# A change to a kernel

A Trainium2 kernel in raw Bass. Each change is traced through the code before it is run; then its result is given, and at the end why.

## The inputs

From the reference program:

~~~python
D_MODEL = 1024
BATCH = 1
SEQ = 256
DEPTH = 2
HEAD_DIM = 64
ATTN_SCALE = HEAD_DIM ** -0.5
ROPE_THETA = 10000.0
Q_BLOCK = 128
NEG_INF = -1e30
NORM_EPS = 1e-6
A_HEADS = D_MODEL // (4 * HEAD_DIM)
A_KV_HEADS = max(1, A_HEADS // 2)
A_WINDOW = 128
B_HEADS = D_MODEL // (4 * HEAD_DIM)
B_KV_HEADS = 1
CMP_STRIDE = 16
CMP_LEN = 2 * CMP_STRIDE
CMP_HIDDEN = 4 * HEAD_DIM
SLC_LEN = 64
SLC_TOPK = 16
NSA_WINDOW = 512
SLC_FORCED_SCORE = 1e9
C_HEAD_DIM = 128
C_HEADS = D_MODEL // (2 * C_HEAD_DIM)
CONV_WIDTH = 4
GDN_CHUNK = 64
D_FF_RAW = -(-8 * D_MODEL // 3)
D_FF = -(-D_FF_RAW // 256) * 256
A_Q = A_HEADS * HEAD_DIM
A_KV = A_KV_HEADS * HEAD_DIM
B_Q = B_HEADS * HEAD_DIM
B_KV = B_KV_HEADS * HEAD_DIM
B_GATES = 3 * B_HEADS
C_QK = C_HEADS * C_HEAD_DIM
MIX_WIDTH = A_Q + B_Q + C_QK
IN_SPLITS = (A_Q, A_KV, A_KV, B_Q, B_KV, B_KV, B_KV, B_KV, B_KV, B_KV, B_GATES, 3 * C_QK, C_QK, C_HEADS, C_HEADS)
IN_WIDTH = sum(IN_SPLITS)
N_HEADS = 16
A_HEADS_2 = 8
def setup_inputs(seed=0):
    out = dict(first_inputs(seed))
    for name, value in second_inputs(seed + 1).items():
        if name != "x":
            out[name + "_2"] = value
    return out
def setup_inputs(seed=0):
    import zlib
    import numpy as np
    out = dict(_drawn_inputs(seed))
    spreads = {}
    factors = {'attn_sinks': 5.828,
     'cmp_pe_k': 8.0,
     'cmp_pe_v': 3.861,
     'idx_k_norm_2': 3.211,
     'ffn_norm_2': 2.752,
     'conv_b_2': 2.769,
     'final_norm_2': 2.835}
    for name, (base, spread) in spreads.items():
        noise = np.random.default_rng([zlib.crc32(name.encode()), seed]).standard_normal(out[name].shape)
        drawn = base * np.exp(spread * noise) if base else spread * noise
        out[name] = jnp.asarray(drawn.astype(out[name].dtype))
    for name, factor in factors.items():
        out[name] = (out[name] * factor).astype(out[name].dtype)
    return out
~~~

## The kernel

This version passes the check below. Parts that the changes do not touch are left out, as marked.

~~~python
import concourse.bass as bass
from concourse import mybir
from contextlib import ExitStack
F32 = mybir.dt.float32
F32R = mybir.dt.float32r
ALU = mybir.AluOpType
ACT = mybir.ActivationFunctionType
AX = mybir.AxisListType
P = 128
S = 256
QT = S // P
D = 1024
# ... lines 13 to 16 left out
DFF = 2816
FT = DFF // P
CH = 512
# ... lines 20 to 51 left out
class Chain:
    def __init__(self, eng, sem):
        self.eng, self.sem, self.n = eng, sem, 0
    def mark(self, ins):
        self.n += 1
        ins.then_inc(self.sem, 1)
    def wait(self):
        self.eng.wait_ge(self.sem, self.n)
    def __call__(self, ins):
        self.mark(ins)
        self.wait()
def hybrid_then_mixture(nc, xT, c, vec1, vec2, consts, dist, table, ada, w_mix, w_tok, w_cmp, w_out, w_gu, w_dn,
# ... lines 64 to 103 left out
    for l in range(L1):
# ... lines 105 to 111 left out
        phase(f"dn{l}", DOWN, FT * P // 2)
# ... lines 113 to 117 left out
    phase("down0", DOWN, FT * P // 2)
# ... lines 119 to 121 left out
    phase("down1", DOWN, FT * P // 2)
    ada_at.extend([None] * 2)
    ada_alone = [m for m in range(ADA) if ada_at[m] is None]
    on_pe = [m for m in range(ADA) if ada_at[m] is not None]
    def halves_before(m):
        return 6 * (m // ADA_L) + m % ADA_L - ADA_FIRST
    def ada_bank(m):
        return m + 2
    late = [u for l in range(L1) for u in range(phases[f"out{l}"]["u0"], phases[f"out{l}"]["u0"] + AHEAD)]
    norm_input = [None, "out0", "dn0", "out1", "dn1", None, "o0", "down0", "o1", "down1"]
    in_place = 4
    late_norms = ("dn1", "down0")
    added = [n for n in range(len(norm_input)) if norm_input[n] in ("out0", "out1", "o0", "o1", "down1")]
    own_gap = [n for n in range(len(norm_input)) if n not in (4, 5, 7)]
    sq_before = [sum(5 if i in added else 4 for i in own_gap if i < n) for n in range(len(norm_input))]
    split_norms = [n for n in range(len(norm_input) - 1) if n != in_place]
    norm_end = [KT * (n + 1 - (n >= in_place)) for n in range(len(norm_input))]
    ctx = ExitStack()
    with ctx:
        def sb(name, shape):
            return ctx.enter_context(nc.sbuf_tensor(name, shape, F32))
        def sem(name):
            return ctx.enter_context(nc.semaphore(name))
        first_byte = (nc.sbuf_base + 31) // 32 * 32
        ring = sb("ring", [P, SLOTS, KT * CH])
        h = sb("h", [P, KT, S])
        mix = sb("mix", [P, KT, S])
        lg = sb("lg", [P, DEPTH, NG, S])
        arena = sb("arena", [P, 23104])
        sizes = dict(ring=4 * SLOTS * KT * CH, h=4 * KT * S, mix=4 * KT * S, lg=4 * DEPTH * NG * S)
        x = sb("x", [P, KT, S])
        v1 = sb("v1", [P, L1, V1W])
        v2 = sb("v2", [P, 2, V2W])
        cn = sb("cn", [P, CNW])
        c_in = sb("c_in", [P, KT])
        c_silu = sb("c_silu", [P, KT])
        c_wide = sb("c_wide", [P, KT, 32])
        table_sb = sb("table_sb", [33, 16])
        mod = sb("mod", [P, L1, 48])
        gain = sb("gain", [P, L1, 2, KT])
        std = sb("std", [P, S])
        rstd = sb("rstd", [P, S])
        sg = sb("sg", [P, 2, S])
        small = sb("small", [P, 176])
        pT = sb("pT", [P, 2, QT, NG * P])
        negm = sb("negm", [P, DEPTH, NG])
        sums = sb("sums", [P, DEPTH, NG])
        esink = sb("esink", [P, DEPTH, NG])
        rec = sb("rec", [P, DEPTH, NG])
        kcT = sb("kcT", [P, N_CMP])
        vc = sb("vc", [N_CMP, HD])
        hid = sb("hid", [P, 2, 2, N_CMP])
        def split_part(name, place, skip, *shape):
            at = first_byte
            for n, size in sizes.items():
                if n == place:
                    break
                at += size
            return nc.alloc_sbuf_tensor_at(name, [P, *shape], F32R, offset=at + 4 * skip)
        w_lo = split_part("w_lo", "ring", 0, SLOTS, KT * CH)
        h_lo = split_part("h_lo", "h", 0, KT, S)
        mix_lo = split_part("mix_lo", "mix", 0, KT, S)
        hi_T = split_part("hi_T", "lg", 0, KT, S)
        w_hi = split_part("w_hi", "arena", 6656, AHEAD, HALF)
# ... lines 186 to 191 stand in the diff
                size *= n
            flat = arena[:, at:at + size]
            if len(shape) == 1:
                return flat
            if len(shape) == 2:
                return flat.rearrange("p (a b) -> p a b", a=shape[0])
            return flat.rearrange("p (a b c) -> p a b c", a=shape[0], b=shape[1])
        conv_in = view(0, 12, S + 3)
        conv = view(3108, 12, S)
        kn = view(0, NCH, GD)
        kb = view(1024, NCH, GD)
        vb = view(2048, NCH, GD)
        qn = view(3072, NCH, GD)
        kbg = view(4096, GH, GD)
        qd = view(4608, GH, GD)
        kd = view(5120, GH, GD)
        act_T = view(0, FT, S)
        cv = view(FT * S, 2, 2, S)
        kbqT = view(6656, NCH, 2, GD)
        knT = view(8704, NCH, GD)
        qdT = view(0, GH, GD)
        Dm = view(13312, NCH, P)
        MT = view(5632, NCH, P)
        QKT = view(1024, NCH, P)
        MbT = h[:, :, :].rearrange("p (a c) n -> p a (c n)", a=2).rearrange("p a (c n) -> p a c n", c=NCH)
        X = mix[:, 4:8, :].rearrange("p c (a n) -> p (c a) n", a=2)
        cmp_part = view(5632, CH)
        tok = pT[:, :, :, :].rearrange("p a t n -> p a (t n)").rearrange("p a (c n) -> p a c n", c=NCH)
        XT = view(16384, NCH, P)
        T1 = view(17408, NCH, P)
        U = view(3072, NCH, GD)
        wT = view(512, GH, P)
        st = view(12800, GH, GD)
        z = view(19456, QT, GH * GD)
        tokp = view(20480, QT, TOKW)
        gB = view(13312, NCH, P)
        sq_tok = view(17408, NCH, GD)
        o_n = view(15360, NCH, GD)
        raw = view(21056, 8, S)
        dist_sb = view(21056, 2, BIAS_W)[0:33]
        tab_rows = view(21824, 2, BIAS_W)[0:16]
        rot = view(14336, 7, S)
        xpe = view(16384, 2, CMP_PAIRS * 32).rearrange("p a (k n) -> p a k n", k=CMP_PAIRS)
        tmp = sg
        acc = view(18432, 2, CH)
        ada_late = view(19008, KT, CH)
        late_sums = pT[:, :, 0, :]
        qk2 = view(0, 25, S)
        vv2 = view(12800, QT, 1024)
        bias2 = view(14912, 2, 16, S)
        lg_odd = view(14912, DEPTH, NG * S).rearrange("p a (s n) -> p a s n", s=NG)
        wi = view(6400, QT, 16)
        wi_rows = pT[0:16, 0, 0, 0:S]
        max8 = view(6432, 8)
        rel = mix[:, :, :].rearrange("p (a s) n -> p a s n", a=2)
        lg_even = view(19008, DEPTH, NG * S).rearrange("p a (s n) -> p a s n", s=NG)
        score, selm, work = view(22080, QT, S), view(22592, QT, S), sg
        bank = ctx.enter_context(nc.psum_tensor("bank", [P, 8, 512], F32))
        late_squares = mix[:, :, :].rearrange("p (a b) n -> p a (b n)", a=4)
        SQ_SLOT = (0, 1, 2, 1, 2, 1, 3, 2)
        r_first = sg[:, 1, :]
# ... lines 253 to 372 left out
        def stage(name, us, logits_at=None):
            stages[name] = (len(units), len(units) + len(us))
            for i, U in enumerate(us):
                U["b"] = (i - len(us)) % DEPTH
                U["lg"] = (lg if logits_at is None else logits_at)[:, U["b"]]
                U["bank"] = 4 if logits_at is None else 2
            units.extend(us)
        LO, HI = slice(0, HD), slice(HD, P)
        def hybrid_units(l):
            us = []
            for qt in range(QT):
                qs, w = slice(qt * P, qt * P + P), P * (qt + 1)
                rows = [(0, LO), (1, LO), (0, HI), (1, HI)]
                us.append(dict(
# ... lines 387 to 390 left out
                    start=True, end=True, qs=qs, mix_at=0, gate=None))
            heads = [(0, LO), (1, LO), (0, HI), (1, HI)]
            def both(v):
                return [[(0, 2, LO, 0, v), (2, 4, HI, 0, v)]]
            for qt in range(QT):
# ... lines 396 to 400 left out
                us.append(dict(
                    q=[raw[r, 3 + t, qs] for t, r in heads], k=[kcT[r, :] for _, r in heads], w=N_CMP,
                    bias=over(cm, NG), valid=over(cval, NG), sink=None, gate=gates[0],
                    pv=both(lambda kt: vc[:, :]), start=True, end=False, qs=qs, mix_at=2))
                us.append(dict(
                    q=[rot[r, 3 + t, qs] for t, r in heads],
                    k=[rot[r, 5 if r is LO else 6, 0:w] for _, r in heads], w=w,
                    bias=causal, sink=None, gate=gates[1],
                    pv=both(lambda kt: tokp[:, kt, 2 * HD:3 * HD]), start=False, end=False, qs=qs, mix_at=2))
                us.append(dict(
                    q=[rot[r, 3 + t, qs] for t, r in heads],
                    k=[rot[r, 6 if r is LO else 5, 0:w] for _, r in heads], w=w,
                    bias=causal, sink=None, gate=gates[2],
                    pv=both(lambda kt: tokp[:, kt, 3 * HD:4 * HD]), start=False, end=True, qs=qs, mix_at=2))
            return us
        def biased_units(q0, k0, v0, groups, bset, g0, sel, step=2):
            us = []
            for g in range(groups):
                for qt in range(QT):
# ... lines 420 to 422 left out
                    us.append(dict(
                        q=[qk2[r, q0 + step * g + t, qs] for t, r in rows],
                        k=[qk2[r, k0 + step * g + t, 0:w] for t, r in rows], w=w,
                        bias=bias2[:, bset, NG * (g0 + g):NG * (g0 + g) + NG, S - w:S], sink=None, gate=None,
# ... lines 427 to 443 left out
        def skewed(a):
            return bass.AP(tensor=bias_wide.tensor, offset=a * 16 * P * BIAS_W + P - 1,
# ... lines 446 to 448 left out
        def _(sp):
# ... lines 450 to 455 left out
            def load_phase(name, src, per_chunk, size):
# ... lines 457 to 461 left out
                if turns > 1:
                    with sp.Fori(0, turns) as i:
                        for j in range(SLOTS):
                            sp.wait_ge(gemm_ready, i * (SLOTS * per_chunk) + e0 + per_chunk * (j + 1))
                            sp.dma_start(ring[:, (n0 + j) % SLOTS, 0:size].rearrange("p (a n) -> p a n", a=1),
                                         src[bass.ds(i * SLOTS + SLOTS + j, 1)].rearrange("a p n -> p a n"))\
# ... lines 468 to 476 left out
            for l in range(L1):
# ... lines 478 to 508 left out
                if l == 0:
                    sp.dma_start(v2[:, :, :], vec2).then_inc(vec2_in, 16)
                    sp.wait_ge(tab_out, 16)
                    sp.dma_start(bias_wide, bass.AP(tensor=bias_dram.tensor, offset=0,
                                                    ap=[[BIAS_W, 32], [0, P], [1, BIAS_W]])).then_inc(wide_out, 16)
                load_phase(f"gu{l}", w_gu[l], 4, full)
                load_phase(f"dn{l}", w_dn[l], 2, FT * P)
# ... lines 516 to 525 left out
            load_phase("down0", w_dn2[0], 2, FT * P)
# ... lines 527 to 529 left out
            load_phase("down1", w_dn2[1], 2, FT * P)
# ... lines 531 to 535 left out
        def _(pe):
# ... lines 537 to 553 left out
            def three(out, w_parts, x_parts, start, stop):
                (wh, wl), (xh, xl) = w_parts, x_parts
                nc.tensor.matmul(out, wh, xh, start=start, stop=False)
                nc.tensor.matmul(out, wh, xl, start=False, stop=False)
                return nc.tensor.matmul(out, wl, xh, start=False, stop=stop)
            def channel_tile(out, w, col, src, k0=0, ks=KT, width=P):
                (wh, wl), (xh, xl) = w, src
                for k in range(ks):
                    last = three(out, (wh[:, k, col:col + width], wl[:, k, col:col + width]),
# ... lines 563 to 568 left out
            def first_tiles(w, src, ready):
                (wh, wl), (xh, xl) = w, src
                for k in range(KT):
                    ready(k)
                    for m in range(2):
                        cs = slice(m * P, m * P + P)
                        last = three(bank[:, m, 0:S], (wh[:, k, cs], wl[:, k, cs]), (xh[:, k, :], xl[:, k, :]),
# ... lines 576 to 578 left out
            def token_tile(out, w, lo, hi, src, qt, k0=0, ks=KT):
                (wh, wl), (xh, xl) = w, src
                qs = slice(qt * P, qt * P + P)
                for k in range(ks):
                    last = three(out, (xh[:, k0 + k, qs], xl[:, k0 + k, qs]), (wh[:, k, lo:hi], wl[:, k, lo:hi]),
# ... lines 584 to 647 left out
            def modulations(m0, m1):
                for m in range(m0, m1):
                    pe.wait_ge(acc_ready, m + 1)
                    for t in range(4):
                        at = MOD_COL + 4 * m + t
                        if ada_at[m] is not None:
# ... lines 654 to 659 left out
            def scores(u):
                U = units[u]
# ... lines 662 to 670 left out
                    last = nc.tensor.matmul(bank[:, U["bank"] + s // 2, (s % 2) * S:(s % 2) * S + U["w"]],
                                            U["q"][s], U["k"][s], start=True, stop=True)
# ... lines 673 to 684 left out
            def values(u):
                U = units[u]
# ... lines 687 to 857 left out
                    last = nc.tensor.matmul(bank[:, 0, i * P:i * P + P], wT[:, i, :], st[:, i, :], start=True, stop=True)
                last.then_inc(ws_ready, 1)
                pe.wait_ge(vnew_ready, l + 1)
                for i in range(GH):
                    nc.tensor.matmul(bank[:, 2, i * P:i * P + P], qdT[:, i, :], st[:, i, :], start=True, stop=False)
                    last = nc.tensor.matmul(bank[:, 2, i * P:i * P + P], QKT[:, GH + i, :], U[:, GH + i, :],
                                            start=False, stop=True)
                last.then_inc(o_ready, 1)
                for cc in range(2):
                    pe.wait_ge(on_ready, 2 * l + cc + 1)
                    group(l, 13 + cc, [o_n[:, GH * cc + i, :] for i in range(GH)])
                    pe.wait_ge(mix_ready, 3 * l + 2 * cc + 1)
                    for half in range(2):
                        out_half(l, half, 4 * cc, 4 * cc + 4)
                for half in range(2, 4):
                    out_half(l, half, 0, KT)
            def out_half(l, half, k0, k1):
                ph = phases[f"out{l}"]
                half_in(ph["u0"] + half)
                wh, wl = split_half(ph["u0"] + half, CH // 2)
                for m in range(2):
                    cs = slice(m * P, m * P + P)
                    if 2 * half + m == KT - 1:
                        pe.wait_ge(gemm_freed, ph["t0"] + 1)
                    for k in range(k0, k1):
                        last = three(bank[:, MIXED_BANKS[2 * half + m], 0:S], (wh[:, k, cs], wl[:, k, cs]),
                                     (hi_T[:, k, :], mix_lo[:, k, :]), k == 0, k == KT - 1)
                    if k1 == KT:
                        last.then_inc(gemm_ready, 1)
            def up(name, first, m_next=None):
                ph = phases[name]
                u0, t0 = ph["u0"], ph["t0"]
                def one(j, split, free):
                    for part in range(2):
                        pe.wait_ge(w_lo_ready, split + part)
                        w = split_half(u0 + 2 * j + part, CH // 2)
                        if j + part == 0:
                            pe.wait_ge(gemm_freed, free + 1)
                            first_tiles(w, (hi_T, h_lo), normalised(first))
                            continue
                        for m in range(2):
                            pe.wait_ge(gemm_freed, free + 2 * part + m)
                            channel_tile(bank[:, 2 * part + m, 0:S], w, m * P, (hi_T, h_lo)).then_inc(gemm_ready, 1)
                turns = 11 // SLOTS
                pe.wait_ge(gemm_freed, t0)
                def turn(first, end):
                    with pe.Fori(first, end) as i:
                        for j in range(SLOTS):
                            one(j, i * (2 * SLOTS) + u0 + 2 * j + 1, i * (4 * SLOTS) + t0 + 4 * j - 3)
                if m_next:
                    turn(0, 2)
                    modulations(m_next - 1, m_next)
                    turn(2, turns)
                else:
                    turn(0, turns)
                for j in range(SLOTS * turns, 11):
                    if m_next and j == SLOTS * turns:
                        modulations(m_next, m_next + 1)
                    one(j, u0 + 2 * j + 1, t0 + 4 * j - 3)
            def down(name, done):
                ph = phases[name]
                def part_sum(j, part):
# ... lines 920 to 929 stand in the diff
                        m = ADA_L + NEXT_ADA.index(j)
                        if m == ADA_L:
                            pe.wait_ge(mod_read, 2)
                        modulations(m, m + NEXT_ADA.count(j))
                pe.wait_ge(hidden_ready, done - 5)
                part_sum(0, 0)
                part_sum(1, 0)
                next_modulation(1)
                pe.wait_ge(hidden_ready, done)
                part_sum(0, 1)
                part_sum(1, 1)
                for j in range(2, KT):
                    next_modulation(j)
                    if j >= 3:
                        pe.wait_ge(gemm_freed, ph["t0"] + j - 2)
                    for part in range(2):
                        part_sum(j, part)
            pe.wait_ge(tables_in, 16 * 2)
            for a in range(2):
                last = nc.tensor.matmul(bank[0:16, a, 0:BIAS_W], table_sb[:, :], dist_sb[:, a, :], start=True, stop=True)
            last.then_inc(tab_ready, 1)
            pe.wait_ge(c_ready, 1)
            ada_dots(0)
            ada_dots(1)
            pe.wait_ge(first_in, 16 * 3)
            norm_sums(0)
            ada_dots(2)
            pe.wait_ge(std_ready, 1)
            modulations(0, ADA_FIRST - 1)
            ada_dots(ADA_FIRST - 1)
            modulations(ADA_FIRST - 1, ADA_FIRST)
            n = 0
            for l in range(L1):
                if l:
                    pe.wait_ge(mod_read, 4)
                    norm_sums(n)
                    stream_on(4)
                pe.wait_ge(tab_copied, 2)
                m = ADA_L * l + ADA_FIRST
                input_columns(l, normalised(norm_end[n] - KT))
                mixing(l)
                norm_sums(n + 1)
                stream_on(4)
                up(f"gu{l}", norm_end[n + 1] - KT, m + 7)
                down(f"dn{l}", 11 * (l + 1))
                n += 2
            def woven_halves(t0, h0):
                def taken(tiles):
                    pe.wait_ge(gemm_freed, t0 + tiles)
                def columns_half(i, j):
                    half_in(h0 + i)
                    w = split_half(h0 + i, CH // 2)
                    for m in range(2):
                        taken(max(j + m - 2, 0))
                        channel_tile(bank[:, WOVEN[(j + m) % 3], 0:S], w, m * P, (hi_T, h_lo)).then_inc(gemm_ready, 1)
                def tokens_half(i, j):
                    part = i % 2
                    half_in(h0 + i)
                    w = split_half(h0 + i, CH // 2)
                    for qt in range(QT):
                        if part == 0:
# ... lines 991 to 996 left out
            def out_part(l, half, k0, k1, tiles=(0, 1)):
                out = phases[f"o{l}"]
                half_in(out["u0"] + half)
                wh, wl = split_half(out["u0"] + half, CH // 2)
                for m in tiles:
# ... lines 1002 to 1005 left out
                    for k in range(k0, k1):
                        last = three(bank[:, OUT_BANKS[j], 0:S], (wh[:, k, cs], wl[:, k, cs]),
# ... lines 1008 to 1213 left out
        def _(act):
            ch = Chain(act, act_chain)
            def norm_squares(n):
                ph = phases[norm_input[n]] if norm_input[n] else None
                for j in range(4):
                    if ph:
                        each = (ph["u1"] - ph["u0"]) // 4
                        ahead = [ph["u0"] + each * j + i + AHEAD for i in range(each)]
# ... lines 1222 to 1237 left out
            def norm_high(n, shift=None):
                for k in range(KT):
                    act.wait_ge(hn_ready, KT * split_norms.index(n) + k + 1)
                    if shift is None:
                        ins = nc.scalar.activation(hi_T[:, k, :], h[:, k, :], ACT.Copy)
                    else:
                        ins = nc.scalar.activation(hi_T[:, k, :], h[:, k, :], ACT.Identity, bias=shift[:, k:k + 1])
                    ins.then_inc(h_hi_ready, 1)
            def high(u, turn=None, late_now=False):
# ... lines 1247 to 1252 left out
                elif part == 0 or u == 1:
                    act.wait_ge(slot_in[slot], arrived if turn is None else turn * 16 + arrived)
                if u >= AHEAD:
                    used = halves[u - AHEAD][3]
                    act.wait_ge(gemm_ready, used if turn is None else turn * (4 * SLOTS) + used)
# ... lines 1258 to 1276 left out
            def exps(u):
# ... lines 1278 to 1282 left out
                if U["sink"] is not None:
# ... lines 1284 to 1427 left out
            def hidden_high(j):
                at = slice(2 * j, 2 * j + 2) if isinstance(j, int) else bass.ds(j * 2, 2)
                nc.scalar.activation(act_hi[:, at, :], act_T[:, at, :], ACT.Copy).then_inc(act_hi_ready, 1)
# ... lines 1431 to 1445 left out
            for l in range(L1):
# ... lines 1447 to 1462 left out
                def gate_chunk(j, turn=None):
                    step = 0 if turn is None else turn * (4 * SLOTS)
                    chunk = j if turn is None else turn * SLOTS + j
# ... lines 1466 to 1625 left out
            for l, woven_layer in enumerate((even_layer, odd_layer)):
# ... lines 1627 to 1633 left out
                def value_chunk(j, turn=None):
                    step = 0 if turn is None else turn * (4 * SLOTS)
                    chunk = j if turn is None else turn * SLOTS + j
# ... lines 1637 to 1639 left out
                    products = (0 if turn is None else turn * (2 * SLOTS)) + FT * l + 2 * j + 1
                    for b in range(2):
                        act.wait_ge(gemm_ready, step + ph["e0"] + 4 * j + 2 * b + 2)
                        act.wait_ge(act_ready, products)
                        for half in range(2):
                            at = 4 * j + 2 * b + half if turn is None else turn * (4 * SLOTS) + 4 * j + 2 * b + half
                            at = slice(at, at + 1) if turn is None else bass.ds(at, 1)
# ... lines 1647 to 1662 left out
        def _(dve):
# ... lines 1664 to 1675 left out
            def normalise(n, scale, shift=None):
# ... lines 1677 to 1680 left out
                for k in range(KT):
                    dve.wait_ge(h_hi_ready, KT * split_norms.index(n) + k + 1)
                    if shift is None:
                        ins = V.tensor_tensor(h_lo[:, k, :], h[:, k, :], hi_T[:, k, :].bitcast(F32), ALU.subtract)
                    else:
                        ins = V.scalar_tensor_tensor(out=h_lo[:, k, :], in0=h[:, k, :], scalar=shift[:, k:k + 1],
                                                     in1=hi_T[:, k, :].bitcast(F32), op0=ALU.add, op1=ALU.subtract)
                    ins.then_inc(h_ready, 1)
                    if k + NORM_AHEAD < KT:
                        normalise_tile(k + NORM_AHEAD, scale, h, hn_ready)
                if norm_input[n]:
                    low(phases[norm_input[n]]["u1"] - 1 + AHEAD)
            def low(u, turn=None, late_now=False):
# ... lines 1694 to 1697 left out
                dve.wait_ge(w_hi_ready, u + 1 if turn is None else turn * (2 * SLOTS) + u + 1)
# ... lines 1699 to 1708 left out
            def hidden_low(j, done):
                dve.wait_ge(act_hi_ready, done)
                at = slice(2 * j, 2 * j + 2) if isinstance(j, int) else bass.ds(j * 2, 2)
                V.tensor_tensor(act_lo[:, at, :], act_T[:, at, :], act_hi[:, at, :].bitcast(F32), ALU.subtract)\
                    .then_inc(hidden_ready, 1)
            def logits(u):
# ... lines 1715 to 1720 left out
                ch(V.scalar_tensor_tensor(out=out, in0=s_ps, scalar=U.get("row_scale", SCALE), in1=U["bias"], op0=ALU.mult, op1=ALU.add))
                if U.get("sel") is not None:
                    ch(V.tensor_tensor(out, out, U["sel"], ALU.add))
                red = V.tensor_reduce(out=negm[:, b, :], in_=out, op=ALU.max, axis=AX.X, negate=True)
                if U["sink"] is not None:
# ... lines 1726 to 1728 left out
                    red = V.tensor_tensor(esink[:, b, :], U["sink"], negm[:, b, :], ALU.add)
                red.then_inc(logits_done, 1)
            def recip(u):
                U, b = units[u], units[u]["b"]
                dve.wait_ge(exps_done, u + 1)
                if U["sink"] is not None:
                    ch(V.tensor_tensor(sums[:, b, :], sums[:, b, :], esink[:, b, :], ALU.add))
                r = V.reciprocal(rec[:, b, :], sums[:, b, :])
                if U["gate"] is not None:
                    ch(r)
                    r = V.tensor_tensor(rec[:, b, :], rec[:, b, :], U["gate"], ALU.mult)
                r.then_inc(rec_ready, 1)
            def evac(u):
                U = units[u]
# ... lines 1743 to 1755 left out
            def gates(l):
                dve.wait_ge(gate_exp, l + 1)
                ch(V.tensor_scalar(small[:, 0:32], small[:, 0:32], 1.0, None, ALU.add))
# ... lines 1759 to 1761 left out
                ch(V.tensor_tensor(ga3, tokp[:, :, A_COL:A_COL + 4], over(vec(l, "dt"), QT), ALU.add))
# ... lines 1763 to 1765 left out
            def log_decays(l):
                dve.wait_ge(g_fun, 4 * l + 2)
                ch(V.tensor_tensor(relu, relu, ga, ALU.add))
# ... lines 1769 to 1801 left out
            def rope(l, t):
# ... lines 1803 to 1806 left out
                V.tensor_tensor(rot[:, t, :], tmp[:, 0, :], tmp[:, 1, :], ALU.add).then_inc(rope_done, 1)
                dve.wait_ge(rope_done, 7 * l + t + 1)
            def blocks(l):
                ch(V.memset(xpe[:, :, :, :], 0.0))
                dve.wait_ge(gemm_freed, phases[f"in{l}"]["t0"] + 8)
                for kv, pe_name in enumerate(("pe_k", "pe_v")):
                    for two, rows in enumerate((LO, HI)):
                        base = raw[rows, 6 + kv, :].rearrange("p (n q a) -> p a q n", q=8, a=2)[:, two]
                        for hf in range(2):
                            last = V.tensor_tensor(
                                xpe[rows, kv, 8 * hf:8 * hf + 8, 0:N_CMP], base[:, :, hf:hf + N_CMP],
                                along(vec(l, pe_name)[rows, 8 * hf:8 * hf + 8], N_CMP), ALU.add)
                    last.then_inc(xpe_ready, 1)
            def convolution(l, part):
                cw = vec(l, "conv").rearrange("p (j t) -> p j t", j=4)
                dve.wait_ge(gemm_freed, phases[f"conv{l}"]["t0"] + 4 * part + 4)
                for tap in range(3):
                    if tap:
                        ch.wait()
                    for t in range(4 * part, 4 * part + 4):
                        ins = V.scalar_tensor_tensor(out=conv[:, t, :], in0=conv_in[:, t, tap:tap + S],
                                                     scalar=cw[:, tap, t:t + 1], in1=conv[:, t, :],
                                                     op0=ALU.mult, op1=ALU.add)
                        if tap == 2 and t % 4 == 3:
                            ins.then_inc(conv_ready, 1)
                        else:
                            ch.mark(ins)
            def input_columns(l):
                u0 = phases[f"conv{l}"]["u0"]
                def lows(i0, i1):
                    for i in range(i0, i1):
                        low(u0 + i)
# ... lines 1839 to 1848 left out
                V.tensor_scalar(ga, ga, 1.0, None, ALU.add).then_inc(g_arg, 1)
# ... lines 1850 to 1867 left out
            def mixing(l):
                u0 = stages[f"hybrid{l}"][0]
                logits(u0)
                for b in range(4):
                    dve.wait_ge(kq_ready, 4 * l + b + 1)
                    ps = bank[:, b, :].rearrange("p (i a n) -> p i a n", i=2, a=2)
                    ch.mark(V.tensor_tensor(MT[:, 2 * b:2 * b + 2], ps[:, :, 0, :], Dm[:, 2 * b:2 * b + 2], ALU.mult))
                    ch.mark(V.tensor_tensor(QKT[:, 2 * b:2 * b + 2], ps[:, :, 1, :], Dm[:, 2 * b:2 * b + 2], ALU.mult))
# ... lines 1876 to 1881 left out
                for lv in range(LEVELS):
                    there = 0 if lv % 2 else 2
                    for half in range(2):
                        hs = slice(4 * half, 4 * half + 4)
                        if lv == 0:
                            dve.wait_ge(mb_ready, l * LEVELS + 1)
                            dve.wait_ge(t1_ready, l * 2 * LEVELS + half + 1)
                            ps = bank[:, half, :].rearrange("p (a n) -> p a n", a=4)
                            V.tensor_tensor(X[:, hs], over(ident, 4), ps, ALU.subtract)
                            V.tensor_tensor(XT[:, hs], over(ident, 4), MbT[:, 0, hs], ALU.subtract).then_inc(x_upd, 1)
                        else:
# ... lines 1893 to 1895 left out
                            if lv < LEVELS - 1:
                                ps = bank[:, there, :].rearrange("p (a n) -> p a n", a=4)
                                V.tensor_tensor(X[:, hs], X[:, hs], ps, ALU.subtract)
                            ps = bank[:, there + 1, :].rearrange("p (a n) -> p a n", a=4)
                            V.tensor_tensor(XT[:, hs], XT[:, hs], ps, ALU.subtract).then_inc(x_upd, 1)
# ... lines 1901 to 1904 left out
                    if lv >= 5:
                        low(phases[f"out{l}"]["u0"] + lv - 5, late_now=True)
# ... lines 1907 to 1927 left out
                    V.tensor_tensor(mix_lo[:, 4:8, cs], bank[:, (3, 1)[cc], :].rearrange("p (a n) -> p a n", a=4),
                                    hi_T[:, 4:8, cs].bitcast(F32), ALU.subtract).then_inc(mix_ready, 1)
                low(phases[f"out{l}"]["u0"] + 2, late_now=True)
            def postponed(k, gain):
                V.tensor_scalar(h[:, k, :], x[:, k, :], gain[:, k:k + 1], None, ALU.mult).then_inc(hn_ready, 1)
            def postponed_low(n, k):
                dve.wait_ge(h_hi_ready, KT * split_norms.index(n) + k + 1)
                V.tensor_tensor(h_lo[:, k, :], h[:, k, :], hi_T[:, k, :].bitcast(F32), ALU.subtract).then_inc(h_ready, 1)
            def add_squares(l, k):
                w = (2 - l) * S
                dve.wait_ge(late_sq, KT * l + k + 1)
                if k > 1:
                    dve.wait_ge(late_added, 5 * l + k - 1)
                V.tensor_tensor(late_squares[:, 0, 0:w], late_squares[:, 0, 0:w], late_squares[:, SQ_SLOT[k], 0:w], ALU.add)\
                    .then_inc(late_added, 1)
            def scale_keys(t, name, tiles):
                dve.wait_ge(gemm_freed, phases[name]["t0"] + tiles)
                V.tensor_tensor(qk2[:, t:t + 2, :], qk2[:, t:t + 2, :], over(rstd[:, :], 2), ALU.mult).then_inc(k_scaled, 1)
            def late_columns(l):
                dve.wait_ge(rows_turned, l + 1)
                if l == 0:
                    ch.mark(V.tensor_copy(wi, bank[:, 5, 16:48].rearrange("p (a n) -> p a n", a=QT)))
                ch(V.tensor_copy(r_column, bank[:, 5, 0:QT]))
                ch(V.tensor_scalar(r_scale, r_column, SCALE, None, ALU.mult))
                if l == 0:
                    for qt in range(QT):
                        last = V.tensor_scalar(wi[:, qt, :], wi[:, qt, :], r_column[:, qt:qt + 1], 16 ** -0.5,
                                               ALU.mult, ALU.mult)
                        ch.mark(last)
                    ch.wait()
                V.tensor_copy(r_column, r_column).then_inc(column_ready, 1)
            def late_norm(l):
                if l:
                    dve.wait_ge(late_std, 3)
                    V.reciprocal(rstd[:, :], std[:, :]).then_inc(row_ready, 1)
                    dve.wait_ge(row_ready, 2)
                    return
                dve.wait_ge(late_std, 1)
                ch(V.reciprocal(r_first, std[:, :]))
                ch(V.tensor_tensor(sg[:, 0, :], bank[:, 6, S:2 * S], r_first, ALU.mult))
                V.tensor_tensor(sg[:, 0, :], sg[:, 0, :], r_first, ALU.mult).then_inc(mean_ready, 1)
                low(phases["first"]["u0"] + AHEAD)
                for k in range(KT):
                    ch.mark(V.scalar_tensor_tensor(out=x[:, k, :], in0=x[:, k, :], scalar=const("final1")[:, k:k + 1],
                                                   in1=r_first, op0=ALU.mult, op1=ALU.mult))
                dve.wait_ge(late_std, 2)
                ch(V.reciprocal(rstd[:, :], std[:, :]))
                V.tensor_tensor(rstd[:, :], rstd[:, :], r_first, ALU.mult).then_inc(row_ready, 1)
                dve.wait_ge(row_ready, 1)
            def residual(name, gate, late=None):
                ph = phases[name]
                each = 2 if ph["kinds"][0] == "down" else 1
                if each == 2:
                    low(ph["u0"] + AHEAD)
                    low(ph["u0"] + 1 + AHEAD)
                for k in range(KT):
                    if name == "dn0" and k == KT - 1:
                        dve.wait_ge(mod_ready, ADA_L + ADA_FIRST)
                        modulation(1, 0, ADA_FIRST)
                        norm_gain(1, 0).then_inc(mod_read, 2)
                        dve.wait_ge(mod_read, 4)
# ... lines 1989 to 2000 stand in the diff
                        dve.wait_ge(gemm_freed, ph["t0"] + k + 1)
                        postponed(k, gain)
                        if k == KT - 1:
                            postponed_low(n, k)
                    used = range(ph["u0"] + 2 * k, ph["u0"] + 2 * k + 2) if each == 2 else [ph["u0"] + k // 2] * (k % 2)
                    for u in used:
                        if u < ph["u1"] - 1 and not (each == 2 and u < ph["u0"] + 2):
                            low(u + AHEAD)
                    if norm_input.index(name) in added and k in (4, 6):
                        dve.wait_ge(sq_ready, sq_before[norm_input.index(name)] + k // 2)
                        ch(V.tensor_tensor(h[:, 0:2, :], h[:, 0:2, :], h[:, k - 2:k, :], ALU.add))
                        if k == 6:
                            V.tensor_tensor(h[:, 0, :], h[:, 0, :], h[:, 1, :], ALU.add).then_inc(sq_added, 1)
                    if late and k < KT - 1:
                        postponed_low(n, k)
                        if 1 <= k <= 5:
                            add_squares(l, k)
            def highest(qt, r0, r1):
                w = P * (qt + 1)
                mask = const("causal0") if qt == 0 else const("causal1")
                if r0 == 0:
                    ch(V.tensor_tensor(work[:, 0, 0:w], score[:, qt, 0:w], mask, ALU.add))
                for r in range(r0, r1):
                    ch(V.max(max8, work[:, r % 2, 0:w]))
                    ch(V.match_replace(work[:, (r + 1) % 2, 0:w], max8, work[:, r % 2, 0:w], -3e38))
                if r1 == 8:
                    ch(V.tensor_scalar(selm[:, qt, 0:w], work[:, 0, 0:w], -2e38, NEG, ALU.is_gt, ALU.mult))
            def modulation(l, m0, m1, read=None):
                at = MOD_COL + 4 * ADA_L * l
                ins = V.tensor_tensor(mod[:, l, 4 * m0:4 * m1], bank[:, 7, at + 4 * m0:at + 4 * m1],
                                      vec(l, "ada_b")[:, 4 * m0:4 * m1], ALU.add)
                if read:
                    ins.then_inc(read, 1)
                    dve.wait_ge(read, 2 + 3 * l)
                else:
                    ch(ins)
            def norm_gain(l, part):
                return V.scalar_tensor_tensor(out=gain[:, l, part, :], in0=mod[:, l, 24 * part + 8:24 * part + 16],
                                              scalar=1.0, in1=vec(l, ("norm_mix", "norm_ffn")[part]),
                                              op0=ALU.add, op1=ALU.mult)
            V.memset(conv_in[:, :, 0:3], 0.0).then_inc(act_ready, 1)
            dve.wait_ge(act_ready, 1)
            dve.wait_ge(c_ready, 1)
            rms(0)
            n = 0
            for l in range(L1):
                if l:
                    ch(V.memset(conv_in[:, :, 0:3], 0.0))
                if l == 0:
                    dve.wait_ge(first_in, 16 * 3)
                    low(0)
                    dve.wait_ge(mod_ready, ADA_FIRST)
                    modulation(0, 0, ADA_FIRST)
                    norm_gain(0, 0).then_inc(mod_read, 1)
                    dve.wait_ge(mod_read, 1)
                normalise(n, gain[:, l, 0, :], mod[:, l, 0:8])
                m = ADA_L * l + ADA_FIRST
                input_columns(l)
                mixing(l)
                dve.wait_ge(mod_ready, m + 6)
                modulation(l, ADA_FIRST, ADA_L - 2)
# ... lines 2062 to 2066 left out
                def gate_chunk(j, turn=None):
                    step = 0 if turn is None else turn * (4 * SLOTS)
                    tiles = 0 if turn is None else turn * (2 * SLOTS)
                    for b in range(2):
                        dve.wait_ge(sg_ready, tiles + FT * l + 2 * j + b + 1)
                        dve.wait_ge(gemm_ready, step + ph["e0"] + 4 * j + 2 * b + 2)
                        at = 2 * j + b if turn is None else turn * (2 * SLOTS) + 2 * j + b
                        at = slice(at, at + 1) if turn is None else bass.ds(at, 1)
# ... lines 2075 to 2077 left out
                        low(ph["u0"] + 2 * j + b + AHEAD, turn)
                    hidden_low(j if turn is None else turn * SLOTS + j,
                               (0 if turn is None else turn * SLOTS) + 11 * l + j + 1)
# ... lines 2081 to 2093 left out
            def index_sums(i):
                g, qt, w = i // QT, i % QT, P * (i % QT + 1)
                dve.wait_ge(ix_relu, i + 1)
                for s in range(NG):
                    col = wi[:, qt, NG * g + s:NG * g + s + 1]
                    src = rel[:, i % 2, s, 0:w]
                    if g == 0 and s == 0:
                        ins = V.tensor_scalar(score[:, qt, 0:w], src, col, None, ALU.mult)
                    else:
                        ins = V.scalar_tensor_tensor(out=score[:, qt, 0:w], in0=src, scalar=col,
                                                     in1=score[:, qt, 0:w], op0=ALU.mult, op1=ALU.add)
                    if s == NG - 1:
                        ins.then_inc(ix_acc, 1)
                        dve.wait_ge(ix_acc, i + 1)
                    else:
                        ch(ins)
            def even_layer():
# ... lines 2111 to 2113 left out
                for i in range(1, 4):
                    low(h0 + i + AHEAD)
                dve.wait_ge(gemm_freed, phases["even"]["t0"])
                V.tensor_tensor(qk2[:, 24, :], qk2[:, 24, :], rstd[:, :], ALU.mult).then_inc(k_scaled, 1)
                low(h0 + 4 + AHEAD)
# ... lines 2119 to 2123 left out
                low(h0 + 5 + AHEAD)
                low(h0 + 6 + AHEAD)
                index_sums(0)
                index_sums(1)
                low(h0 + 7 + AHEAD)
                index_sums(2)
                index_sums(3)
                low(h0 + 8 + AHEAD)
# ... lines 2132 to 2134 left out
                low(h0 + 9 + AHEAD)
# ... lines 2136 to 2140 left out
                low(h0 + 10 + AHEAD)
                recip(u0)
                highest(0, 4, 8)
                low(h0 + 11 + AHEAD)
# ... lines 2145 to 2148 left out
                low(h0 + 12 + AHEAD)
# ... lines 2150 to 2153 left out
                low(h0 + 13 + AHEAD)
# ... lines 2155 to 2159 left out
                low(h0 + 14 + AHEAD)
# ... lines 2161 to 2164 left out
                low(h0 + 15 + AHEAD)
# ... lines 2166 to 2169 left out
                low(h0 + 16 + AHEAD)
                evac(u0 + 4)
                scale_keys(14, "even", 24)
                low(h0 + 17 + AHEAD)
# ... lines 2174 to 2182 left out
            def odd_layer():
# ... lines 2184 to 2186 left out
                low(h0 + AHEAD)
                late_norm(1)
                scale_keys(2, "odd", 4)
                low(h0 + 1 + AHEAD)
                low(h0 + 2 + AHEAD)
                late_columns(1)
                logits(u0)
                low(h0 + 3 + AHEAD)
                logits(u0 + 1)
                recip(u0)
                low(h0 + 4 + AHEAD)
                recip(u0 + 1)
                low(h0 + 5 + AHEAD)
                evac(u0)
                scale_keys(6, "odd", 10)
                low(h0 + 6 + AHEAD)
                logits(u0 + 2)
                evac(u0 + 1)
                low(h0 + 7 + AHEAD)
# ... lines 2206 to 2208 left out
                low(h0 + 8 + AHEAD)
                logits(u0 + 4)
                recip(u0 + 3)
                low(h0 + 9 + AHEAD)
# ... lines 2213 to 2216 left out
                low(h0 + 10 + AHEAD)
# ... lines 2218 to 2221 left out
                low(h0 + 11 + AHEAD)
# ... lines 2223 to 2232 left out
            for l, woven_layer in enumerate((even_layer, odd_layer)):
                low(phases[late_norms[l]]["u1"] - 1 + AHEAD)
# ... lines 2235 to 2239 left out
                def value_chunk(j, turn=None):
                    step = 0 if turn is None else turn * (4 * SLOTS)
                    tiles = 0 if turn is None else turn * (2 * SLOTS)
                    for b in range(2):
                        dve.wait_ge(cv_ready, tiles + FT * l + 2 * j + b + 1)
                        for tap in (1, 0):
                            shift = 2 - tap
                            for half in range(2):
                                at = 4 * j + 2 * b + half
                                at = slice(at, at + 1) if turn is None else bass.ds(turn * (4 * SLOTS) + at, 1)
                                if tap == 0:
                                    dve.wait_ge(tap_done, step + 2 * FT * l + 4 * j + 2 * b + half + 1)
                                V.scalar_tensor_tensor(out=cv[:, b, half, shift:S], in0=bank[:, 2 * b + half, 0:S - shift],
                                                       scalar=cw[:, tap, at], in1=cv[:, b, half, shift:S],
                                                       op0=ALU.mult, op1=ALU.add)\
                                    .then_inc(tap_done if tap else gemm_freed, 1)
                        low(ph["u0"] + 2 * j + b + AHEAD, turn)
                    for b in range(2):
                        dve.wait_ge(sg_ready, tiles + FT * (L1 + l) + 2 * j + b + 1)
                        dve.wait_ge(gemm_freed, step + ph["t0"] + 4 * j + 2 * b + 2)
                        at = 2 * j + b
                        at = slice(at, at + 1) if turn is None else bass.ds(turn * (2 * SLOTS) + at, 1)
                        V.tensor_tensor(act_T[:, at, :], sg[:, b, :].rearrange("p (a n) -> p a n", a=1),
                                        cv[:, b, 0, :].rearrange("p (a n) -> p a n", a=1), ALU.mult).then_inc(act_ready, 1)
                    hidden_low(j if turn is None else turn * SLOTS + j,
                               (0 if turn is None else turn * SLOTS) + 11 * (L1 + l) + j + 1)
# ... lines 2266 to 2274 left out
        def _(pool):
            ch = Chain(pool, pool_chain)
            G = nc.gpsimd
            def probabilities(u):
# ... lines 2279 to 2281 left out
                ins = G.tensor_tensor(out, out, along(rec[:, b, :], w), ALU.mult)
                if U.get("valid") is not None:
                    ch(ins)
                    ins = G.tensor_tensor(out, out, U["valid"], ALU.mult)
                ins.then_inc(probs_ready, 1)
# ... lines 2287 to 2293 left out
            def weigh(m, half, m_next):
# ... lines 2295 to 2301 left out
                if half == 0:
                    pool.wait_ge(mod_ready, m - 1)
                    ch(G.tensor_tensor(out, ada_late[:, 0, :], ada_late[:, 1, :], ALU.add))
                for k in range(max(k0, 2), k0 + KT // 2):
                    last = G.tensor_tensor(out, out, ada_late[:, k, :], ALU.add)
# ... lines 2307 to 2311 left out
                if m_next is not None:
# ... lines 2313 to 2379 left out
def kernel(**inputs):
# ... lines 2381 to 2394 left out
    def pairs(w):
        lo, hi = w[:, :DFF].reshape(-1, FT, P), w[:, DFF:].reshape(-1, FT, P)
# ... lines 2397 to 2417 left out
    for l in range(2):
        cw, cb = pairs(a["conv_w_2"][l]), pairs(a["conv_b_2"][l][None])
        vec2.append(np.concatenate([
            cols(a["attn_norm_2"][l]), cols(a["ffn_norm_2"][l]),
            cw.reshape(3, 2 * FT, P).transpose(2, 0, 1).reshape(P, -1), cols(cb)], axis=1))
# ... lines 2423 to 2461 left out
~~~

## The check

Each version is built for the chip and then run in the instruction-level simulator with its race detector on. The run must end, and the outputs must be finite and agree with the reference within bounds. A version can fail by a data race, a semaphore race, a deadlock, NaN or inf, wrong values, a read of memory that it has not written, or a refusal by the build. The simulator fills memory that was never written with NaN and refuses most reads of bytes that still belong to an earlier tile.

## Change 1, to the kernel above

~~~diff
--- before.py
+++ after.py
@@ -186,6 +186,10 @@
         mix_hi_woven = split_part("mix_hi_woven", "arena", 4096, KT, S)
         act_lo = split_part("act_lo", "arena", 0, FT, S)
         act_hi = split_part("act_hi", "arena", 12800, FT, S)
+        act_both = split_part("act_both", "arena", 0, 12800 + FT * S)
+        def low_and_high(k):
+            low = act_both[:, k * S:(k + 1) * S]
+            return bass.AP(tensor=low.tensor, offset=low.offset, ap=[list(low.ap[0]), [12800, 2], [1, S]])
         def view(at, *shape):
             size = 1
             for n in shape:
@@ -920,10 +924,15 @@
                     u = ph["u0"] + (j + 2 * part if j < 2 else 2 * j + part)
                     half_in(u)
                     wh, wl = split_half(u, P)
+                    both, right = bank[:, 4 + j % 3, :], bank[:, 4 + j % 3, S:2 * S]
                     for k in range(FT // 2):
                         kk = FT // 2 * part + k
-                        last = three(bank[:, 4 + j % 3, 0:S], (wh[:, k, :], wl[:, k, :]),
-                                     (act_hi[:, kk, :], act_lo[:, kk, :]), kk == 0, kk == FT - 1)
+                        if kk < FT - 1:
+                            nc.tensor.matmul(both, wh[:, k, :], low_and_high(kk), start=kk == 0, stop=False)
+                            last = nc.tensor.matmul(right, wl[:, k, :], act_hi[:, kk, :], start=False, stop=False)
+                        else:
+                            nc.tensor.matmul(right, wl[:, k, :], act_hi[:, kk, :], start=False, stop=False)
+                            last = nc.tensor.matmul(both, wh[:, k, :], low_and_high(kk), start=False, stop=True)
                     last.then_inc(gemm_ready, 1)
                 def next_modulation(j):
                     if name == "dn0" and j in NEXT_ADA:
@@ -1989,12 +1998,15 @@
                     dve.wait_ge(gemm_ready, ph["tile_event"][k])
                     at = 4 + k % 3 if each == 2 else OUT_BANKS[k] if name in ("o0", "o1") else \
                         MIXED_BANKS[k] if name.startswith("out") else k % 4
-                    ps = bank[:, at, 0:S]
-                    if gate is None:
-                        ins = V.tensor_tensor(x[:, k, :], x[:, k, :], ps, ALU.add)
-                    else:
-                        ins = V.scalar_tensor_tensor(out=x[:, k, :], in0=ps, scalar=gate[:, k:k + 1], in1=x[:, k, :],
-                                                     op0=ALU.mult, op1=ALU.add)
+                    for part in range(each):
+                        ps = bank[:, at, part * S:(part + 1) * S]
+                        if gate is None:
+                            ins = V.tensor_tensor(x[:, k, :], x[:, k, :], ps, ALU.add)
+                        else:
+                            ins = V.scalar_tensor_tensor(out=x[:, k, :], in0=ps, scalar=gate[:, k:k + 1], in1=x[:, k, :],
+                                                         op0=ALU.mult, op1=ALU.add)
+                        if part < each - 1:
+                            ch(ins)
                     ins.then_inc(gemm_freed, 1)
                     if late:
                         l, n, gain = late
~~~

### Trace

1. The hunks in order.
- Hunk 1: adds `act_both`, an F32R alias over `arena` at skip 0, 12800 + FT*S = 12800 + 5632 = 18432 elements wide, and `low_and_high(k)`, a moving operand with pattern `[partition, [12800, 2], [1, S]]`.
- Hunk 2: in PE `part_sum`, the three 256-column matmuls per k become two: one of 512 columns into `both` = `bank[:, 4 + j % 3, :]`, one of 256 columns into `right` = columns 256:512 of that bank. `gemm_ready` stays on the last matmul.
- Hunk 3: DVE `residual` adds `each` halves of the bank into `x[:, k, :]`, with `ch(ins)` between them; `gemm_freed` goes on the last add.

2. Extent of `act_both`. `arena` is `[P, 23104]`; 18432 elements from skip 0 end inside it. `alloc_sbuf_tensor_at` places it over bytes that exist, so no space is added.

3. The pattern of `low_and_high`. At kk = 0 it reads elements 0:256 and 12800:13056. At kk = 10: 2560:2816 and 15360:15616. At kk = 21: 5376:5632 and 18176:18432, the last element of the row exactly. Does a later dim step across a partition? The step 12800 is below the row of 18432 and below the 16-bit limit 32768 that the Trainium skill, "SBUF — State Buffer", gives for a step. `low.ap[0]` keeps the partition step of one row. The first block is `act_lo[:, kk, :]` (skip 0), the second `act_hi[:, kk, :]` (skip 12800). Left half of the output gets wh·lo, right half gets wh·hi.

4. Legality of the wide matmul. The moving operand has 2 × 256 = 512 elements, the output 512 fp32 columns, which is one 2 KiB bank, the limit for one matmul. Both inputs are F32R, as `wh` and `act_hi` are. The output pattern is `[P, 512]` and the moving pattern `[P, 2, 256]`; the element counts agree. Whether the builder demands equal ranks is not shown in the printed lines and is a residual risk.

5. Who writes the bytes under the new name? No instruction writes `act_both`. The bytes are written as `act_lo` by `hidden_low` (`V.tensor_tensor(act_lo[:, at, :], ...)`) and as `act_hi` by `hidden_high`. The tensors are fixed-address aliases: `hidden_low` reads `act_T`, a view of `arena` at 0, and writes `act_lo` over the same bytes. The check refuses reads of bytes that belong to an earlier tile; here the bytes were written in this phase, by address, before the read. Whether the simulator tracks ownership by tensor name for an alias that is never written is not stated in the Trainium skill. This is the second residual risk, with outcome G. The bytes 5632:12800 between the blocks are never addressed by the pattern.

6. Order of those reads. `pe.wait_ge(hidden_ready, done - 5)` with done = 11 gives 6 chunks, tiles 0..11; part 0 reads kk 0..10. `pe.wait_ge(hidden_ready, done)` precedes part 1, kk 11..21. `hidden_low` waits `act_hi_ready` before it increments `hidden_ready`, so both blocks are covered. A race detector that used the bounding range 0..18432 rather than exact elements would see chunks 6..10 still being written during part 0; the exact pattern for kk = 10 ends at 2816 and 15616, below chunk 6 at 3072 and 15872.

7. Accumulation bits. kk = 0: `both` with start=True clears the bank's bits and writes all 512 columns, setting them. `right` with start=False then adds wl·hi. kk = 1..20 add likewise. kk = 21: `right` first, then `both` with stop=True. Only one start per tile, so no second `first_mm` clears an open group, the fault the Trainium skill, "PSUM — Partial Sum Buffer", warns of. j = 0 and j = 1 interleave in banks 4 and 5, separate banks. The total is left + right = wh·lo + wh·hi + wl·hi, the three terms of `three`.

8. `gemm_ready`. One increment per `part_sum`, as before. At part 0 it rides on the `right` matmul of kk = 10, at part 1 on `both` of kk = 21. The Trainium skill, "TensorE: Matmul & The Clock Gate", states that matmuls start and end in program order, so the last one covers the reads of `wh` and `wl` that the weight reload waits on. Counts are unchanged.

9. New footprint: columns 256:512 of banks 4, 5, 6 during `down`. Who else uses them? `late_norm(0)` reads `bank[:, 6, S:2 * S]`, and `late_columns` reads `bank[:, 5, 16:48]` and `0:QT`. The old start=True already cleared the bits of the whole bank but left data in 256:512 alone; now that data is overwritten. Is `bank[:, 6, S:2*S]` live during a down phase? It holds the late sum of squares for `dn1`. It is built from `late_squares` after `add_squares`, and read after `late_std` ≥ 1, in the layer that follows `residual("dn1")` on DVE. The matmul that writes it is left out. Bank 6 holds tiles j = 2 and 5; the squares of all 8 tiles of x are complete only after `gemm_freed` of tile 5, which now rides on the second add, the read of the right half. `late_norm(0)` runs before `down0` reaches PE, since `up` needs DVE's later work. The modulations use bank 7 (`bank[:, 7, at + ...]`). `ada_bank(m) = m + 2` gives banks whose use is in lines left out; a concurrent engine access to banks 4–6 would already be a bank conflict at any column.

10. Reuse of banks by later tiles. j = 3 writes bank 4 after `gemm_freed ≥ t0 + 1`, tile 0 freed. j = 5: t0 + 3, tile 2, bank 6. j = 7: t0 + 5, tile 4, bank 5. `gemm_freed` increments after part 1's read, and part 0 is complete by `ch`. The scores at `U["bank"]` 4 and 5, earlier users of right halves, belong to mixing, before the out projection that writes into these banks' phase and before the norm that `up` waits on.

11. DVE chain. For each = 2: part 0 reads 0:256, `ch(ins)` marks and waits, part 1 reads `x[:, k, :]` after it. With a gate, x + g·left + g·right is correct. Is `ch` safe with fixed counts? `Chain.n` is a Python counter; `residual` is an unrolled loop outside `Fori`, so the counts stay consistent, provided no `Fori` body uses `ch`; the printed `gate_chunk` and `value_chunk` do not. The counter grows by 8 × 4 = 32. For each = 1 the loop runs once with columns 0:256 and no `ch`, the old instruction. One PSUM input per instruction holds.

12. Weighing. No printed line shows a fault: extents, bits, counts and sums close. The risks left, in order: a refusal of the never-written alias `act_both` (G), a builder refusal of the 3-D moving pattern (H), a hidden live value in a right half (F or B). The riskiest new access is the 512-column write into bank 4 + j % 3, closed by `pe.wait_ge(gemm_freed, ph["t0"] + j - 2)` with `gemm_freed` on the second add. The forecast is a pass.

Verdict before the run: it passes the check (chance of passing: 66 in 100).

### Result

The version read memory that it had not written, or went out of bounds.

~~~text
RuntimeError: Attempt to read data for sbuf tensor act_both_57 (id: 41) accessed memory that's potentially conflicting with
  - act_lo_55 (line 180, 
~~~

## Trying a fix

Step 5 found the risk. The cut message refuses a read through `act_both_57` of bytes belonging to `act_lo_55`, whose shown line is 180. `low_and_high` reads the unwritten alias. Writers and reader need one tensor, so `act_lo` and `act_hi` become views of `act_both`.

~~~diff
--- before.py
+++ after.py
@@ -185,7 +185,7 @@
         w_hi = split_part("w_hi", "arena", 6656, AHEAD, HALF)
         mix_hi_woven = split_part("mix_hi_woven", "arena", 4096, KT, S)
-        act_lo = split_part("act_lo", "arena", 0, FT, S)
-        act_hi = split_part("act_hi", "arena", 12800, FT, S)
         act_both = split_part("act_both", "arena", 0, 12800 + FT * S)
+        act_lo = act_both[:, 0:FT * S].rearrange("p (a n) -> p a n", a=FT)
+        act_hi = act_both[:, 12800:12800 + FT * S].rearrange("p (a n) -> p a n", a=FT)
         def low_and_high(k):
             low = act_both[:, k * S:(k + 1) * S]
~~~

Both writes and all down reads now name `act_both`, at the same addresses and with dtype F32R. Slicing by `bass.ds` works on such a view, as `act_T` shows. No space, semaphore count or order changes. The remaining risks are a check that takes the whole span between the two blocks, where `w_hi` lies, a left-out use that needs a tensor handle, and a refusal of the three-dimensional moving pattern. A pass is more likely than not. Chance of passing: 77 in 100.

The patched version passed the check.

The run confirms that the naming was what the check refused, and that the moving pattern and the right bank halves are accepted. The patched version was not run on a chip. Addresses, semaphores and matmuls are as before, so the patch quiets the check, adds no order and gives up nothing of the change. The forecast's "all down reads" is too wide: `wh[:, k, :]` and `wl[:, k, :]` are not taken from `act_both`.

## Why change 1 failed

The rule comes from the check: the simulator refuses most reads through one SBUF tensor of bytes that still belong to another, this matmul's among them.

The original kernel was protected because `three` read `act_hi` and `act_lo` under the names that wrote them.

By the code only the checker objects: the refused and the patched version address the same bytes, and `pe.wait_ge(hidden_ready, done - 5)` and `pe.wait_ge(hidden_ready, done)` order the reads. Neither version was run on a chip.

The trace in hindsight. Step 5 reached the place: "No instruction writes `act_both`." It then weakened the finding with "here the bytes were written in this phase, by address, before the read", and left open whether the simulator tracks ownership by tensor name. The check's wording, bytes "that still belong to an earlier tile", points to ownership by tensor. The printed code agrees: `act_lo`, `act_hi` and `h_lo` are each written under their own name before a matmul reads them, although they alias `arena` or `h`.

Step 12 is false in "No printed line shows a fault", and it named the 512-column PSUM write as the riskiest access while listing the alias first among the risks.

The extents and counts of steps 3, 6 and 10 recount correctly. The other risks, the 3-D moving pattern and the right bank halves, remain in the patched version, which the check accepted.

To carry over. When a change allocates a new fixed-address tensor over bytes of existing tensors and reads through it, check that those bytes were last written, before the read, through that same tensor. If only the older tensors write them, expect the simulator to refuse most such reads, however well semaphores order them.
